# A change to a kernel

A Trainium2 kernel in Tile. Each change is traced through the code before it is run; then its result is given, and at the end why.

## The inputs

From the reference program:

~~~python
D_MODEL = 1024
BATCH = 1
SEQ = 512
DEPTH = 2
GRID_W = 64
CTX_LEN = 256
CHUNK = 128
A_GROUPS = 4
A_W = D_MODEL // 2
A_GROUP_DIM = A_W // A_GROUPS
B_HEAD_DIM = 64
B_W = D_MODEL // 2
B_HEADS = B_W // B_HEAD_DIM
WIN_H = 8
WIN_W = 16
MIX_IN = 2 * A_W + 3 * B_W
MIX_OUT = A_W + B_W
CONV_K = 31
CONV_W = D_MODEL
FFN = 4 * D_MODEL
N_EVEN = (DEPTH + 1) // 2
N_ODD = DEPTH // 2
EPS = 1e-6
NEG = -1e30
kernel_name = "hybrid_gmlp_natten_conformer_dit"
_drawn_inputs = setup_inputs
def setup_inputs(seed: int = 0) -> dict:
    key = jax.random.key(seed)
    ks = jax.random.split(key, 24)
    f32 = jnp.float32
    nrm = lambda k, shape, s: jax.random.normal(k, shape, f32) * s
    D = D_MODEL
    return {
        "x": nrm(ks[0], (BATCH, SEQ, D), 1.0),
        "c": nrm(ks[1], (BATCH, D), 1.0),
        "ctx": nrm(ks[2], (BATCH, CTX_LEN, D), 1.0),
        "c_ctx": nrm(ks[3], (D,), 1.0),
        "w_mod": nrm(ks[4], (DEPTH, D, 6 * D), 0.5 * D ** -0.5),
        "b_mod": nrm(ks[5], (DEPTH, 6 * D), 0.02),
        "norm_g": 1.0 + nrm(ks[6], (DEPTH, 2, D), 0.05),
        "w_in": nrm(ks[7], (N_EVEN, D, MIX_IN), D ** -0.5),
        "w_out": nrm(ks[8], (N_EVEN, MIX_OUT, D), MIX_OUT ** -0.5),
        "ln_v_g": 1.0 + nrm(ks[9], (N_EVEN, A_W), 0.05),
        "w_sp": nrm(ks[10], (N_EVEN, A_GROUPS, CHUNK, CHUNK), CHUNK ** -0.5),
        "b_sp": 1.0 + nrm(ks[11], (N_EVEN, A_GROUPS, CHUNK), 0.1),
        "rpb": nrm(ks[12], (N_EVEN, B_HEADS, 2 * WIN_H - 1, 2 * WIN_W - 1), 0.1),
        "w_pw1": nrm(ks[13], (N_ODD, D, 2 * CONV_W), D ** -0.5),
        "b_pw1": nrm(ks[14], (N_ODD, 2 * CONV_W), 0.02),
        "w_dw": nrm(ks[15], (N_ODD, CONV_K, CONV_W), CONV_K ** -0.5),
        "b_dw": nrm(ks[16], (N_ODD, CONV_W), 0.02),
        "ln_c_g": 1.0 + nrm(ks[17], (N_ODD, CONV_W), 0.05),
        "ln_c_b": nrm(ks[18], (N_ODD, CONV_W), 0.02),
        "w_pw2": nrm(ks[19], (N_ODD, CONV_W, D), CONV_W ** -0.5),
        "b_pw2": nrm(ks[20], (N_ODD, D), 0.02),
        "w_ff1": nrm(ks[21], (DEPTH, D, FFN), D ** -0.5),
        "w_ff2": nrm(ks[22], (DEPTH, FFN, D), FFN ** -0.5),
        "final_g": 1.0 + nrm(ks[23], (D,), 0.05),
    }
def setup_inputs(seed=0):
    import zlib
    import numpy as np
    out = dict(_drawn_inputs(seed))
    spreads = {}
    factors = {'ctx': 129.424,
     'ln_v_g': 7.194,
     'b_sp': 3.472,
     'rpb': 52.464,
     'b_pw1': 8.0,
     'b_dw': 8.0,
     'ln_c_g': 6.062,
     'ln_c_b': 28.23,
     'b_pw2': 8.0,
     'c_ctx': 8.0}
    for name, (base, spread) in spreads.items():
        noise = np.random.default_rng([zlib.crc32(name.encode()), seed]).standard_normal(out[name].shape)
        drawn = base * np.exp(spread * noise) if base else spread * noise
        out[name] = __import__('jax').numpy.asarray(drawn.astype(out[name].dtype))
    for name, factor in factors.items():
        out[name] = (out[name] * factor).astype(out[name].dtype)
    return out
~~~

## The kernel

This version passes the check below. Parts that the changes do not touch are left out, as marked.

~~~python
import math
from collections import deque
from contextlib import ExitStack
import numpy as np
import concourse.bass as bass
import concourse.tile as tile
from concourse import mybir
from concourse._compat import with_exitstack
F32 = mybir.dt.float32
F32R = mybir.dt.float32r
AF = mybir.ActivationFunctionType
ALU = mybir.AluOpType
AX = mybir.AxisListType
P = 128
D = 1024
KC = D // P
T = 512
TC = 256
H = T // 2
EPS = 1e-6
NEG = -1e30
CONV_K = 31
PAD = CONV_K // 2
VECTOR_CONV = (1, 2)
V_BMOD = 0
V_NG = V_BMOD + 96
V_FG = V_NG + 32
V_LNV = V_FG + 8
V_BPW1 = V_LNV + 4
V_WDW = V_BPW1 + 16
V_BDW = V_WDW + 8 * CONV_K
V_LCG = V_BDW + 8
V_LCB = V_LCG + 8
V_BPW2 = V_LCB + 8
NV = V_BPW2 + 8
C_ID = 0
C_HEAD = C_ID + P
C_TAP = C_HEAD + 2
C_MASK = C_TAP + 32
NC_ = C_MASK + 3 * 256
KSTART = [0, 8, 24, 32]
KKIND = [0, 1, 1, 2]
@with_exitstack
def body(ctx: ExitStack, tc: tile.TileContext, I: dict, out: bass.AP):
# ... lines 45 to 47 left out
    cp = ctx.enter_context(tc.tile_pool(name="consts", bufs=1))
    wp = ctx.enter_context(tc.tile_pool(name="weights", bufs=1))
    bp = ctx.enter_context(tc.tile_pool(name="blocks", bufs=1))
    pp = ctx.enter_context(tc.tile_pool(name="psum", bufs=8, space=bass.MemoryType.PSUM))
    uid = [0]
    def nm(s):
        uid[0] += 1
        return f"{s}_{uid[0]}"
    def bank():
        return pp.tile([P, 512], F32, tag="ps", name=nm("ps"))
    def blk(dt=F32, s="b"):
        return bp.tile([P, 512], dt, tag="blk", name=nm(s), bufs=18)
    def slot(dt=F32, cols=512, s="t"):
        return bp.tile([P, cols], dt, tag="tmp", name=nm(s), bufs=6)
    def small(cols=8, s="sm"):
        return bp.tile([P, cols], F32, tag="small", name=nm(s), bufs=24)
    HALVES = [(0, H), (H, T)]
    def mm3(ps, w, a, first, last):
        pe.matmul(ps, w[0], a[0], start=first, stop=False)
        pe.matmul(ps, w[1], a[0], start=False, stop=False)
        pe.matmul(ps, w[0], a[1], start=False, stop=last)
    def split(hi, lo, src, e=None, el=None):
        (e or act.copy)(hi, src)
        (el or dve).tensor_tensor(lo, src, hi.bitcast(F32), op=ALU.subtract)
    class Pieces:
        def __init__(self, parts):
            self.parts = parts
        def __getitem__(self, at):
            _, k, c = at
            return self.parts[k // 2][:, k % 2, c]
    class Weights:
        def __init__(self, srcs):
            self.srcs = srcs
            self.raws, self.his, self.extra = {}, {}, {}
            self.loaded = self.cut = self.used = self.freed = 0
        def load(self):
            n = self.loaded
            if n >= len(self.srcs):
                return
            self.loaded += 1
            t = wp.tile([P, KC, 256], F32, tag="raw", name=nm("raw"), bufs=2)
            sync.dma_start(t, self.srcs[n].rearrange("p (k c) -> p k c", c=256))
            self.raws[n] = t
        def piece(self, i, q, el=None):
            if q == 0:
                if i in self.extra:
                    parts = self.extra[i]()
                else:
                    hl = [wp.tile([P, KC, 256], F32R, tag=t, name=nm(t), bufs=2) for t in ("whi", "wlo")]
# ... lines 97 to 105 left out
        def pieces(self, n=1, el=None):
            for _ in range(n):
                i, q = divmod(self.cut, 4)
                held = sum(t not in self.extra for t in range(self.freed, i))
                if i >= self.loaded or (held > 1 and i not in self.extra):
                    return
                self.piece(i, q, el)
        def use(self):
            i = self.used
            self.used += 1
            while self.cut < 4 * (i + 1):
                before = self.cut
                self.pieces()
                assert self.cut > before
            return self.his.pop(i)
        def free(self):
            self.freed += 1
# ... lines 123 to 131 left out
    W = Weights([w_in[i] for i in (4, 5, 8, 9, 6, 7, 2, 3, 0, 1)] + [I["w_out"][i] for i in range(4)]
                + ff_srcs[0] + [I["w_pw1"][i] for i in range(8)] + [I["w_pw2"][i] for i in range(4)]
                + ff_srcs[1])
    aux = deque()
    def work(us):
        while aux and us > 0:
            queue = aux[0]
            cost, go = queue.popleft()
            go()
            us -= cost
            if not queue:
                aux.popleft()
            elif len(aux) > 1:
                aux[0], aux[1] = aux[1], aux[0]
    def steps(m, w, c, acts, evac, t0=0, t1=T, ks=range(KC), every=2):
        ks = list(ks)
        ps = bank()[:, : t1 - t0]
        for n, k in enumerate(ks):
            mm3(ps, (w[0][:, k, c : c + P], w[1][:, k, c : c + P]),
                (acts[k][0][:, t0:t1], acts[k][1][:, t0:t1]), n == 0, n == len(ks) - 1)
            if n % every == every - 1 and n < len(ks) - 1:
                yield
        run(evac(m, ps, t0, t1))
        yield
    def run(gen):
        for _ in gen or ():
            pass
    def together(ms, acts, evac, t0=0, t1=T, ks=range(KC), hook=None):
        ks = list(ks)
        pss = [bank()[:, : t1 - t0] for _ in ms]
        for n, k in enumerate(ks):
            a = acts[k][0][:, t0:t1], acts[k][1][:, t0:t1]
            for (m, w, c), ps in zip(ms, pss):
                pe.matmul(ps, w[0][:, k, c : c + P], a[0], start=n == 0, stop=False)
                pe.matmul(ps, w[1][:, k, c : c + P], a[0], start=False, stop=False)
            for (m, w, c), ps in zip(ms, pss):
                pe.matmul(ps, w[0][:, k, c : c + P], a[1], start=False, stop=n == len(ks) - 1)
            if hook:
                hook(n)
        return [lambda m=m, ps=ps: evac(m, ps, t0, t1) for (m, w, c), ps in zip(ms, pss)]
    def chunk(m, w, c, acts, evac, us, ks=range(KC), t0=0, t1=T, np_=2, el=None):
        ks = list(ks)
        ps = bank()[:, : t1 - t0]
        for n, k in enumerate(ks):
            mm3(ps, (w[0][:, k, c : c + P], w[1][:, k, c : c + P]),
                (acts[k][0][:, t0:t1], acts[k][1][:, t0:t1]), n == 0, n == len(ks) - 1)
        W.pieces(np_, el)
        work(us)
        run(evac(m, ps, t0, t1))
    ma = ExitStack()
    mpa = ma.enter_context(tc.tile_pool(name="mixer_a", bufs=1))
    def aslot(dt=F32, s="a"):
        return mpa.tile([P, 512], dt, tag="ablk", name=nm(s), bufs=12)
# ... lines 185 to 192 left out
    sp = st.enter_context(tc.tile_pool(name="start", bufs=1))
    wmA = []
    def graw():
        return wp.tile([P, 2048], F32, tag="graw", name=nm("graw"), bufs=1)
    def load_wmA(i):
        w = graw() if i == 0 else sp.tile([P, 2048], F32, name=f"wmA{i}")
        sync.dma_start(w, I["wmA"][i])
        wmA.append(w.rearrange("p (k n) -> p k n", k=4))
    vec = cp.tile([P, NV], F32, name="vec")
    sync.dma_start(vec, I["vec"])
    kon = cp.tile([P, NC_], F32, name="kon")
# ... lines 204 to 213 left out
    ones = cp.tile([P, P], F32, name="ones")
    pool.memset(ones, 1.0)
    epsc = cp.tile([P, 1], F32, name="epsc")
    pool.memset(epsc, EPS)
    expo = cp.tile([P, 16], F32, name="expo")
    pool.memset(expo, -0.5)
    def vcol(base, i, n=1):
        return vec[:, base + i : base + i + n]
    def preload(func):
        act.activation(small(1, "pre"), epsc, func)
    mods = {}
    class SumSq:
        def __init__(self, e=None):
            self.acc = self.late = None
            self.e = e or dve
        def add(self, src, t0, t1):
            if self.acc is None:
                self.acc = blk(s="acc")
                self.done = 0
            if self.done < t1:
# ... lines 234 to 241 left out
        def flush(self):
            if self.late:
                sq, t0, t1 = self.late
                self.e.tensor_tensor(self.acc[:, t0:t1], self.acc[:, t0:t1], sq, op=ALU.add)
                self.late = None
        def total(self, t0, t1):
            self.flush()
            self.ps = bank()[:, : t1 - t0]
            pe.matmul(self.ps, ones, self.acc[:, t0:t1], start=True, stop=True)
        def rstd(self, t0, t1):
            r = slot(cols=t1 - t0, s="rstd")
            act.activation(r, self.ps, AF.Sqrt, bias=epsc, scale=1.0 / D)
            dve.reciprocal(r, r)
            return r
    def gain(norm, s):
        t = small(8, "gs")
        dve.scalar_tensor_tensor(t, s, 1.0, vcol(V_NG, norm * 8, 8), op0=ALU.add, op1=ALU.mult)
        return t
# ... lines 260 to 271 left out
            def low(t=t, sh=sh, hi=hi, lo=lo, k=k):
                if alt(k):
                    pool.tensor_tensor(lo, t, hi.bitcast(F32), op=ALU.subtract)
                else:
                    dve.scalar_tensor_tensor(lo, t, sh, hi.bitcast(F32), op0=ALU.add, op1=ALU.subtract)
# ... lines 277 to 279 left out
    def pair(s="h"):
        return blk(F32R, s + "hi"), blk(F32R, s + "lo")
    sc = blk(s="sc")[:, : KC * 32].rearrange("p (k m) -> p k m", m=32)
    act.activation(sc, cc, AF.Silu)
    ss = SumSq()
# ... lines 285 to 291 left out
        before = sq
    preload(AF.Sqrt)
    cB = cp.tile([P, D], F32, name="cB")
# ... lines 295 to 298 left out
    def silu_rows(i):
        ps = bank()
        pe.matmul(ps, ones, dgs[i], start=True, stop=True)
        return ps
    modA, gsA = [], []
    def mod_products(f):
# ... lines 305 to 318 left out
        m = cp.tile([P, 2, 2, 2], F32, name=f"modA{f}")
        gs = cp.tile([P, 2, 2], F32, name=f"gsA{f}")
# ... lines 321 to 328 left out
    def colA(v, k):
        f, j = divmod(k, 2)
        return gsA[f][:, v, j : j + 1], modA[f][:, v, 0, j : j + 1]
    h = [pair() for _ in range(KC)]
    q0 = [bank() for _ in range(4)]
    def first_products(ks, ns=range(4)):
        for k in ks:
            for n in ns:
                w, c = wqk[n // 2], (n % 2) * P
                mm3(q0[n], (w[0][:, k, c : c + P], w[1][:, k, c : c + P]), h[k], k == 0, k == KC - 1)
    def first_operand(f):
        run(modulate([(x0[k], *colA(0, k), h[k][0], h[k][1]) for k in (2 * f, 2 * f + 1)], r0, lambda k: False))
    pbs = {}
    pm = mod_products(0)
# ... lines 343 to 393 left out
    for l, q in gemv_srcs:
        mods[(l, q)] = cp.tile([P, 8], F32, name=f"mod{l}{q}")
# ... lines 396 to 398 left out
    def gemv_load(i):
        if i < 40:
            if gpool[0] and i % 2:
                t = gpool[0].tile([P, 2048], F32, tag="graw2", name=nm("graw2"), bufs=1)
            else:
                t = graw()
            sync.dma_start(t, I["wmB"][i])
            gemv_tile[i] = t
    def gemv(j):
        i, e = divmod(j, 2)
        l, q = gemv_srcs[j // 8]
        wv = gemv_tile[i][:, e * D : (e + 1) * D]
        dve.tensor_tensor_reduce(
            out=wv, in0=wv, in1=cB, scale=1.0, scalar=vcol(V_BMOD, l * 48 + q * 8 + j % 8),
            op0=ALU.mult, op1=ALU.add, accum_out=mods[(l, q)][:, j % 8 : j % 8 + 1])
        if e:
            del gemv_tile[i]
            while gpool[1] < (i + 3 if gpool[0] else i + 2):
                gemv_load(gpool[1])
                gpool[1] += 1
    def queue_gemv(j0, j1):
        jobs = [(1.2, lambda j=j: gemv(j)) for j in range(j0, j1)]
        if aux:
            aux[0].extend(jobs)
        else:
            aux.append(deque(jobs))
    mix = ExitStack()
    mp = mix.enter_context(tc.tile_pool(name="mixer", bufs=1))
    def mslot(dt=F32, s="m"):
        return mp.tile([P, 512], dt, tag="mblk", name=nm(s), bufs=8)
    def perm(t):
        return t.rearrange("p (b r c) -> p r b c", b=8, r=8)
    def tok(t):
        return t.rearrange("p (r b c) -> p r b c", b=8, r=8)
    q_s, k_s, v_s = {}, {}, {}
    def evac_qk(m, ps, t0, t1):
        kind, p_ = m
        if kind == "q":
            t = slot(s="qt")
            act.activation(perm(t), tok(ps), AF.Copy, scale=0.125)
            pr = (aslot(F32R, "qh"), aslot(F32R, "ql"))
            split(pr[0], pr[1], t, dve.tensor_copy)
            q_s[p_] = pr
        else:
            t = slot(s="kt")
            act.copy(perm(t), tok(ps))
            pr = tuple(mp.tile([P, T + TC], F32R, tag="keys", name=nm(n), bufs=4) for n in ("kh", "kl"))
            split(pr[0][:, :T], pr[1][:, :T], t, dve.tensor_copy)
            k_s[p_] = pr
    def first_v():
        ts = [mp.tile([P, 512], F32R, tag="s", name=nm("w3"), bufs=4) for _ in range(4)]
        lo = wp.tile([P, 2048], F32R, tag="graw", name=nm("w3"), bufs=1)
        return [[t.rearrange("p (k c) -> p k c", c=256) for t in
                 (ts if e == 0 else [lo[:, 512 * q : 512 * q + 512] for q in range(4)])] for e in range(2)]
    W.extra[2] = first_v
    W.pieces(4, pool)
    first_products((6, 7))
    cs = SumSq()
    for k in range(KC):
        cs.add(ctile[k], 0, TC)
    cs.total(0, TC)
    rc = cs.rstd(0, TC)
    hc = []
    for k in range(KC):
        t = mslot(F32R, "hc")
        hc.append((t[:, :TC], t[:, TC:]))
    run(modulate([(ctile[k], *colA(1, k), hc[k][0], hc[k][1]) for k in range(KC)], rc, lambda k: k % 2 == 1))
    preload(AF.Exp)
    for n in range(4):
        evac_qk(("qk"[n % 2], n // 2), q0[n], 0, T)
    def ctx_k(p_, w, c):
        ps = bank()[:, :TC]
        for k in range(KC):
            mm3(ps, (w[0][:, k, c : c + P], w[1][:, k, c : c + P]), hc[k], k == 0, k == KC - 1)
            if k == 3:
                yield
        hi, lo = (t[:, T:] for t in k_s[p_])
        act.copy(hi, ps)
        dve.tensor_tensor(lo, ps, hi.bitcast(F32), op=ALU.subtract)
        yield
    def turn_v(m, t):
        v = mp.tile([P, 7, P], F32, tag="vtok", name=nm("vtok"), bufs=2)
        pa, pb = bank(), bank()
        for i in range(4):
            pe.transpose(pa[:, i * P : (i + 1) * P], t[:, i * P : (i + 1) * P], ident)
        for i in range(3):
            pe.transpose(pb[:, i * P : (i + 1) * P], t[:, i * P + 64 : (i + 1) * P + 64], ident)
        act.copy(v[:, 0:4, :].rearrange("p a b -> p (a b)"), pa)
        act.copy(v[:, 4:7, :].rearrange("p a b -> p (a b)"), pb[:, : 3 * P])
        v_s[m] = v
    later = deque()
    def evac_v(m, ps, t0, t1):
        t = aslot(s="vt")
        act.copy(perm(t), tok(ps))
        later.append(lambda: turn_v(m, t))
    def do_later():
        while later:
            later.popleft()()
    vc = [mp.tile([P, 512], F32, tag="vc", name=f"vc{i}", bufs=2) for i in range(2)]
    def ctx_v(i, w, n):
        ps = bank()[:, :256]
        for k in range(KC):
            hh, hl = hc[k][0][:, n * P : (n + 1) * P], hc[k][1][:, n * P : (n + 1) * P]
            pe.matmul(ps, hh, w[0][:, k, :], start=k == 0, stop=False)
            pe.matmul(ps, hl, w[0][:, k, :], start=False, stop=False)
            pe.matmul(ps, hh, w[1][:, k, :], start=False, stop=k == KC - 1)
            if k == 3:
                yield
        act.copy(vc[n][:, i * 256 : (i + 1) * 256], ps)
        yield
    def ctx_first():
        for i in range(2):
            yield from ctx_k(i, wqk[i], P)
            W.free()
    def values(i, between=tuple):
        w = W.use()
        for e in range(2):
            yield from steps(2 * i + e, w, e * P, h, evac_v)
        yield from between()
        yield from ctx_v(i, w, 0)
        yield from ctx_v(i, w, 1)
        W.free()
        if i == 0:
            do_later()
    def project(p_):
        w = W.use()
        yield from steps(("q", p_), w, 0, h, evac_qk)
        yield from steps(("k", p_), w, P, h, evac_qk)
        yield from ctx_k(p_, w, P)
        W.free()
    biases = mp.tile([P, 13, 256], F32, name="biases")
    pool.memset(biases[:, 12, :], 0.0)
    def load_bias(hd):
        rows = mp.tile([P, 280], F32, tag="rows", name=nm("rows"), bufs=2)
        src = I["rpb"]
        for b in range(2):
            sync.dma_start(
                rows[64 * b : 64 * b + 64, :265],
                bass.AP(src.tensor, src.offset + (7 - hd) * 465 + 8 * b, [[31, 8], [1, 8], [1, 265]]))
        return rows
    def head_bias(hd, rows):
        bt = biases[:, 3 * (hd % 4) : 3 * (hd % 4) + 3, :]
        for kind, sh in enumerate((0, -8, -16)):
            for b in range(2):
                o = 264 - 16 - sh - 16 * b
                back = bass.AP(rows.tensor, rows.offset + o, [rows.ap[0], [-8, 2], [-31, 8], [-1, 8]])
                dve.tensor_tensor(
                    bt[:, kind, 128 * b : 128 * b + 128].rearrange("p (b r c) -> p b r c", r=8, c=8),
                    back,
                    kon[:, C_MASK + kind * 256 + 128 * b : C_MASK + kind * 256 + 128 * b + 128].rearrange(
                        "p (b r c) -> p b r c", r=8, c=8),
                    op=ALU.add)
    gmv = mp.tile([P, 4, 4, 2], F32, name="gmv")
    gn, sg = {}, {}
    def gelu2(dst, ps, n):
        t = slot(cols=n, s="gelu")
        act.activation(t, ps, AF.Square, scale=math.sqrt(0.044715))
        dve.scalar_tensor_tensor(t, t, 1.0, ps, op0=ALU.add, op1=ALU.mult)
        act.activation(t, t, AF.Tanh, scale=math.sqrt(2.0 / math.pi))
        dve.scalar_tensor_tensor(dst, t, 1.0, ps, op0=ALU.add, op1=ALU.mult)
    def gate(i):
        w = W.use()
        for n in range(4):
            ps = bank()[:, :256]
            for k in range(KC):
                hh, hl = h[k][0][:, n * P : (n + 1) * P], h[k][1][:, n * P : (n + 1) * P]
                pe.matmul(ps, hh, w[0][:, k, :], start=k == 0, stop=False)
                pe.matmul(ps, hl, w[0][:, k, :], start=False, stop=False)
                pe.matmul(ps, hh, w[1][:, k, :], start=False, stop=k == KC - 1)
                if k == 3:
                    yield
            if i == 0:
                gn[n] = mslot(s="gn")
            gt = gn[n][:, i * 256 : (i + 1) * 256]
            gelu2(gt, ps, 256)
            for e in range(2):
                bs = small(6, "bs")
                dve.bn_stats(bs, gt[:, e * P : (e + 1) * P])
                dve.bn_aggr(gmv[:, n, 2 * i + e, :], bs)
            yield
        W.free()
    def gate_norm(i):
        sd = small(8, "gsd")
        dve.tensor_scalar(sd.rearrange("p (n e) -> p n e", e=2), gmv[:, :, 2 * i : 2 * i + 2, 1], 4 * EPS, None, op0=ALU.add)
        pool.tensor_tensor(sd, sd, expo[:, :8], op=ALU.pow)
        for n in range(4):
            for e in range(2):
                g = 2 * i + e
                (dve if i else pool).tensor_scalar(gn[n][:, g * P : (g + 1) * P], gn[n][:, g * P : (g + 1) * P],
                                  gmv[:, n, g, 0:1], sd[:, 2 * n + e : 2 * n + e + 1],
                                  op0=ALU.subtract, op1=ALU.mult)
    def spatial(gs):
        for g in gs:
            ps = bank()
            for n in range(4):
                pe.matmul(ps[:, n * P : (n + 1) * P], gn[n][:, g * P : (g + 1) * P], gate_in["wsp"][:, g, :],
                          start=True, stop=True)
            sg[g] = aslot(s="sg")
            dve.scalar_tensor_tensor(
                sg[g].rearrange("p (n q) -> p n q", q=P), ps.rearrange("p (n q) -> p n q", q=P),
                vcol(V_LNV, g), gate_in["bsp"][:, g : g + 1, :].to_broadcast([P, 4, P]), op0=ALU.mult, op1=ALU.add)
            yield
    def evac_u(m, ps, t0, t1):
        u = slot(s="u")
        gelu2(u, ps, T)
        dve.scalar_tensor_tensor(sg[m], sg[m], 0.5, u, op0=ALU.mult, op1=ALU.mult)
    def content():
        w = W.use()
        yield from steps(0, w, 0, h, evac_u)
        yield from spatial((2, 3))
        yield from steps(1, w, P, h, evac_u)
        W.free()
    units = [(p_, j) for p_ in range(4) for j in range(4)]
    sm, pts, po, yb, tot = {}, {}, {}, {}, {}
    def scores(u):
        p_, j = units[u]
        b0 = KSTART[j] // 8
        if j == 0:
            tot[p_] = mp.tile([P, 8], F32, tag="tot", name=nm("tot"), bufs=2)
        def keys(i, e):
            t = k_s[p_][i][64 * e : 64 * e + 64, :]
            return bass.AP(t.tensor, t.offset + b0 * 64, [t.ap[0], [T - b0 * 64, 2], [1, 256]])
        pss = [bank() for e in range(2)]
        for n, (a, b) in enumerate(((0, 0), (0, 1), (1, 0))):
            for e in range(2):
                pe.matmul(pss[e].rearrange("p (a b) -> p a b", b=256),
                          q_s[p_][a][64 * e : 64 * e + 64, j * P : (j + 1) * P], keys(b, e),
                          start=n == 0, stop=n == 2)
        res = []
        for e in range(2):
            hd = 2 * p_ + e
            s = mp.tile([P, 512], F32, tag="s", name=nm("s"), bufs=4)
            t = small(4, "st")
            kind = 3 * (hd % 4) + KKIND[j]
            dve.tensor_tensor_reduce(
                out=s.rearrange("p (a b) -> p a b", b=256), in0=pss[e].rearrange("p (a b) -> p a b", b=256),
                in1=biases[:, kind : 13 : 12 - kind, :], scale=-1.0, scalar=3e38,
                op0=ALU.add, op1=ALU.min, accum_out=t[:, 0:1])
            act.activation(s, s, AF.Exp, bias=t[:, 0:1], scale=-1.0, accum_out=tot[p_][:, 4 * e + j : 4 * e + j + 1])
            res.append(s)
        sm[u] = res
    def turn(u):
        pts[u] = []
        p_, j = units[u]
        if j == 3:
            dve.reciprocal(tot[p_], tot[p_])
        for e in range(2):
            s = sm[u][e]
            pt = bank()
            for i in range(4):
                pe.transpose(pt[:, i * P : (i + 1) * P], s[:, i * P : (i + 1) * P], ident)
            t = mp.tile([P, 512], F32, tag="pt", name=nm("pt"), bufs=2)
            act.copy(t, pt)
            pts[u].append(t)
        del sm[u]
    def weigh(u):
        p_, j = units[u]
        if j == 0:
            po[p_] = bank()
        b0 = KSTART[j] // 8
        i0 = b0 // 2 if b0 % 2 == 0 else 4 + b0 // 2
        for i in range(4):
            for e in range(2):
                hd = 2 * p_ + e
                lv = v_s[p_][:, i0 + i, e * 64 : e * 64 + 64] if i < 2 else vc[i - 2][:, hd * 64 : hd * 64 + 64]
                pe.matmul(po[p_][e * 64 : e * 64 + 64, j * P : (j + 1) * P], lv,
                          pts[u][e][:, i * P : (i + 1) * P], start=i == 0, stop=i == 3)
        del pts[u]
        if j == 3:
            pr = bank()
            for i in range(4):
                for e in range(2):
                    pe.matmul(pr[64 * e : 64 * e + 64, i * P : (i + 1) * P],
                              tot[p_][:, 4 * e + i : 4 * e + i + 1].to_broadcast([P, 64]), ident,
                              start=True, stop=True)
            rs = slot(s="rs")
            act.copy(rs, pr)
            b = aslot(s="yb")
            dve.tensor_tensor(tok(b), perm(po[p_]), perm(rs), op=ALU.mult)
            yb[p_] = b
    rows = {hd: load_bias(hd) for hd in range(2)}
    for n, _ in enumerate(values(0, ctx_first)):
        if n in (6, 8):
            head_bias(n // 2 - 3, rows.pop(n // 2 - 3))
        if n > 7:
            W.pieces(1, pool)
    gemv_load(0)
    queue_gemv(0, 24)
    gate_in = {}
    def filling():
        yield from values(1)
        yield from project(2)
        yield from project(3)
        for name, s in (("bsp", I["b_sp"].partition_broadcast(P)), ("wsp", I["w_spT"])):
            gate_in[name] = mslot(s=name).rearrange("p (g q) -> p g q", q=P)
            sync.dma_start(gate_in[name], s)
        yield from gate(0)
        gate_norm(0)
        yield from gate(1)
        gate_norm(1)
        yield from spatial((0, 1))
        yield from content()
    fill = filling()
    nfill = [0]
    def more(n):
        for _ in range(n):
            if next(fill, 1) is None:
                nfill[0] += 1
            W.pieces(1, pool)
    NU = len(units)
    for u in range(NU):
        p_, j = units[u]
        if p_ < 3 and j in (0, 1):
            rows[2 * p_ + 2 + j] = load_bias(2 * p_ + 2 + j)
        scores(u)
        more(1)
        if u >= 2:
            weigh(u - 2)
        more(1)
        p_, j = units[u]
        if u >= 1:
            turn(u - 1)
        if p_ < 3 and j in (2, 3):
            head_bias(2 * p_ + j, rows.pop(2 * p_ + j))
        more(1)
        work(1 if u in (10, 11) else 2 if u < 13 else 0)
        if u in (7, 11):
            later.popleft()()
        if u >= 8:
            more(1)
    weigh(NU - 2)
    turn(NU - 1)
    more(2)
    weigh(NU - 1)
    more(100)
    y = {}
    def operand(k):
        y[k] = pair(s="y")
        split(y[k][0], y[k][1], yb[k - 4] if k > 3 else sg[k], el=pool if k % 2 else dve)
    w = W.use()
    evs = together([(2, w, 0), (3, w, P)], h, evac_u, hook=lambda n: operand((4, 5, 6, 7, 0, 1)[n - 1]) if 0 < n < 7 else None)
    W.free()
    ev = iter(evs)
    next(ev)()
    W.pieces(1, pool)
    operand(2)
    W.pieces(1, pool)
    next(ev)()
    W.pieces(1, pool)
    operand(3)
    mix.close()
    ma.close()
    xp = ctx.enter_context(tc.tile_pool(name="stream", bufs=1))
    x = xp.tile([P, KC, T], F32, name="x")
    for i in range(2):
        sync.dma_start(x[:, 4 * i : 4 * i + 4, :], I["xT"][:, 4 * i : 4 * i + 4, :])
    def residual(gate, ss):
        def evac(m, ps, t0, t1):
            dve.scalar_tensor_tensor(x[:, m, t0:t1], ps, gate[:, m : m + 1], x[:, m, t0:t1],
                                     op0=ALU.mult, op1=ALU.add)
            if ss is not None:
                ss.add(x[:, m, t0:t1], t0, t1)
        return evac
    def norm_between(acts, evac, ss, norm, l, qs, qc, evac_next, ids, third, ks=range(KC),
                     between=lambda: None, staged=True):
        (a0, a1), (b0, b1) = HALVES
        hs = [pair() for _ in range(KC)]
        W.extra[W.used + 2] = third
        w = W.use()
        for i in range(2):
            chunk(4 + i, w, i * P, acts, evac, 0, ks, np_=4, el="both")
        W.free()
        gs = gain(norm, mods[(l, qc)])
        sh = mods[(l, qs)]
        w = W.use()
        def halves(t0, t1, r):
            return modulate([(x[:, k, t0:t1], gs[:, k : k + 1], sh[:, k : k + 1],
                              hs[k][0][:, t0:t1], hs[k][1][:, t0:t1]) for k in range(KC)], r,
                            lambda k: k % 2 == 1)
        def go(gen, n=1):
            for _ in range(n):
                next(gen, None)
        chunk(6, w, 0, acts, evac, 0, ks, a0, a1, 3, "both")
        seven = together([(7, w, P)], acts, evac, a0, a1, ks)[0]
        seven()
        W.pieces(1, pool)
        box = {}
        def hook(n):
            if n == 4:
                ss.total(a0, a1)
                box["a"] = halves(a0, a1, ss.rstd(a0, a1))
        six = together([(6, w, 0)], acts, evac, b0, b1, ks, hook)[0]
        ma_ = box["a"]
        go(ma_)
        six()
        go(ma_)
        seven = together([(7, w, P)], acts, evac, b0, b1, ks)[0]
        W.free()
        go(ma_, 2)
        seven()
        between()
        go(ma_)
        v0 = W.use()
        v1 = W.use()
        four = [(m, v, c) for m, v, c in zip(ids, (v0, v0, v1, v1), (0, P, 0, P))]
        def hook(n):
            if n == 1:
                ss.flush()
            if n == 3:
                ss.total(b0, b1)
                box["b"] = halves(b0, b1, ss.rstd(b0, b1))
            go(ma_)
            if n > 3:
                go(box["b"])
        ea = together(four, hs, evac_next, a0, a1, hook=hook)
        parts = []
        def hook(n):
            if n < 4 and staged:
                if n == 0:
                    parts.extend(e() for e in ea)
                for e in parts:
                    go(e)
            elif n < 4:
                ea[n]()
            go(box["b"])
            if n > 3:
                W.pieces(1, "both")
        eb = together(four, hs, evac_next, b0, b1, hook=hook)
        W.free()
        W.free()
        for e in eb:
            run(e())
            W.pieces(1)
        return hs
    preload(AF.Sqrt)
    ss = SumSq()
    order = [4, 5, 6, 7, 0, 1, 2, 3]
    res = residual(mods[(0, 2)], ss)
    w = W.use()
    evs = together([(0, w, 0), (1, w, P)], y, res, ks=order, hook=lambda n: W.pieces(n % 2, "both"))
    W.free()
    for e in evs:
        e()
    w = W.use()
    for i in range(2):
        chunk(2 + i, w, i * P, y, res, 0, order, el="both")
    W.free()
    def mlp(l, lead, us, tail):
        ff = ExitStack()
        if not l:
            gpool[0] = gs_.enter_context(tc.tile_pool(name="graw2", bufs=1))
        fp = ff.enter_context(tc.tile_pool(name=f"hidden{l}", bufs=1))
        ss = SumSq()
        hid, zbuf = {}, {}
        def evac1(m, ps, t0, t1):
            if m not in hid:
                hid[m] = tuple(fp.tile([P, T], F32R, tag="hid", name=nm("hid"), bufs=32) for _ in range(2))
            hi, lo = hid[m][0][:, t0:t1], hid[m][1][:, t0:t1]
            if t1 - t0 < T:
                if (m[1] % 2, t0) not in zbuf:
                    zbuf[m[1] % 2, t0] = fp.tile([P, T], F32, tag="hid", name=nm("z"), bufs=32)
                z = zbuf[m[1] % 2, t0][:, m[1] // 2 * H : m[1] // 2 * H + H]
            else:
                z = slot(s="z")
            act.activation(z, ps, AF.Relu)
            yield
            dve.tensor_tensor(z, z, z, op=ALU.mult)
            yield
            act.copy(hi, z)
            yield
            dve.tensor_tensor(lo, z, hi.bitcast(F32), op=ALU.subtract)
        def third():
            ts = [[fp.tile([P, T], F32R, tag="hid", name=nm("w3"), bufs=32) for _ in range(2)] for _ in range(4)]
            return [[t[e].rearrange("p (k c) -> p k c", c=256) for t in ts] for e in range(2)]
        h = lead(evac1, [(0, i) for i in range(4)], third)
        def ff1(g, i):
            w = W.use()
            for e in range(2):
                chunk((g, 2 * i + e), w, e * P, h, evac1, us)
            W.free()
        def ff2(g, i):
            acts = [hid[(g, k)] for k in range(KC)]
            w = W.use()
            ev = residual(mods[(l, 5)], ss if g == 3 else None)
            for e in range(2):
                chunk(2 * i + e, w, e * P, acts, ev, us)
            W.free()
        ff1(0, 2)
        ff1(0, 3)
        for g in range(1, 4):
            ff1(g, 0)
            n2 = 4 if g < 3 else 3
            for i in range(n2):
                ff2(g - 1, i)
            for i in range(1, 4):
                ff1(g, i)
            for i in range(n2, 4):
                ff2(g - 1, i)
        for i in range(2):
            ff2(3, i)
        r = tail([hid[(3, k)] for k in range(KC)], residual(mods[(l, 5)], ss), ss, ff, third)
        return r
    queue_gemv(24, 80)
    def free_gemv():
        ts = [wp.tile([P, 2048], F32R, tag="graw", name=nm("w3"), bufs=1),
              gpool[0].tile([P, 2048], F32R, tag="graw2", name=nm("w3"), bufs=1)]
        return [[t[:, 512 * q : 512 * q + 512].rearrange("p (k c) -> p k c", c=256) for q in range(4)]
                for t in ts]
    TP = T + 2 * PAD + 1
    cv = {}
    def conv_begin():
        conv = ExitStack()
        vp = conv.enter_context(tc.tile_pool(name="conv", bufs=1))
        cv["stack"], cv["vp"] = conv, vp
        wq = vp.tile([P, KC, 32], F32, name="wq")
        sync.dma_start(wq, I["w_taps"])
        cv["wq"] = wq
        cv["matrices"] = {}
        cv["y"], cv["g"], cv["y4"] = {}, {}, {}
    def evac_glu(m, ps, t0, t1):
        kind, c = m
        if kind == "g":
            sg = slot(cols=t1 - t0, s="sg")
            act.activation(sg, ps, AF.Sigmoid, bias=vcol(V_BPW1, 8 + c))
            cv["g"][c, t0] = sg
            return
        vp = cv["vp"]
        if c not in cv["y"]:
            yt = vp.tile([P, TP], F32, tag="ypad", name=nm("ypad"), bufs=6)
            pool.memset(yt[:, :PAD], 0.0)
            pool.memset(yt[:, PAD + T :], 0.0)
            cv["y"][c] = yt
        yt = cv["y"][c]
        dve.scalar_tensor_tensor(yt[:, PAD + t0 : PAD + t1], ps, vcol(V_BPW1, c), cv["g"].pop((c, t0)),
                                 op0=ALU.add, op1=ALU.mult)
        if t1 < T:
            return
        z = vp.tile([P, T], F32, name=nm("zc"), tag="zc", bufs=8)
        zs[c] = z
        if c in VECTOR_CONV:
            def tap(k):
                if k == 0:
                    dve.tensor_scalar(z, yt[:, 0:T], vcol(V_WDW, c * CONV_K), vcol(V_BDW, c),
                                      op0=ALU.mult, op1=ALU.add)
                else:
                    dve.scalar_tensor_tensor(z, yt[:, k : k + T], vcol(V_WDW, c * CONV_K + k), z,
                                             op0=ALU.mult, op1=ALU.add)
            jobs = [(0.7, lambda k=k: tap(k)) for k in range(CONV_K)]
            aux.append(deque(jobs + [(1.8, lambda: take(c))]))
        else:
            for g in range(4):
                y4 = vp.tile([P, T + 28], F32, tag="y4", name=nm("y4"), bufs=12)
                for u in range(4):
                    to, of = y4[32 * u : 32 * u + 32], yt[32 * g : 32 * g + 32, u : u + T + 28]
                    if c == 7 and 4 * g + u > 9:
                        act.copy(to, of)
                    else:
# ... lines 956 to 958 left out
    def conv_weights(c):
        n = (len(cv["matrices"]) - (7 in cv["matrices"])) % 2
        wd = cB if c == 7 else cv["wd"][:, n * 1024 : n * 1024 + 1024]
        wd = cv["matrices"][c] = wd.rearrange("p (a b) -> p a b", b=32)
        pool.tensor_tensor(
            wd, kon[:, C_TAP : C_TAP + 32].unsqueeze(1).to_broadcast([P, 32, 32]),
            cv["wq"][:, c].unsqueeze(2).to_broadcast([P, 32, 32]), op=ALU.mult)
    def conv_steps(c, t0, t1, stops=()):
        wd = cv["matrices"][c]
        ps = bank()[:, : t1 - t0]
        for k in range(8):
            if k in stops:
                yield
            for g in range(4):
                pe.matmul(ps[32 * g : 32 * g + 32, :], wd[:, g * 8 + k, :],
                          cv["y4"][c, g][:, 4 * k + t0 : 4 * k + t1], start=k == 0, stop=k == 7)
        act.activation(zs[c][:, t0:t1], ps, AF.Identity, bias=vcol(V_BDW, c))
        yield
    def conv_pe(c, t0=0, t1=T):
        run(conv_steps(c, t0, t1))
    def colsum(ps, t):
        pe.matmul(ps, ones, t, start=True, stop=True)
# ... lines 981 to 993 left out
    def conv_module(h):
        vp = cv["vp"]
        cv["sums"] = tuple(vp.tile([P, T], F32, name=nm("lsum")) for _ in range(2))
        cv["begun"] = False
        (a0, a1), (b0, b1) = HALVES
        def glu(c):
            w = W.use()
            chunk(("g", c), w, 0, h, evac_glu, 4.0)
            chunk(("a", c), w, P, h, evac_glu, 4.0)
            W.free()
# ... lines 1004 to 1008 left out
        def biased(ms):
            for m in ms:
                act.activation(x[:, m, :], x[:, m, :], AF.Identity, bias=bg[:, m : m + 1])
# ... lines 1012 to 1019 left out
        cv["m0"] = vp.tile([P, T], F32, name="m0")
# ... lines 1021 to 1036 left out
        preload(AF.Silu)
        work(100)
        conv_pe(5, b0, b1)
        take(5)
# ... lines 1041 to 1045 left out
        def sums(t0, t1):
            ps = bank()[:, :4]
            for i in range(4):
                b = t0 + i % 2 * P
                pe.matmul(ps[:, i : i + 1], (lsum, lsq)[i // 2][:, b : b + P], ones[:, :1], start=True, stop=True)
            q = small(8, "q")
            dve.tensor_scalar(q[:, 0:4], ps, 1.0 / D, None, op0=ALU.mult)
            dve.tensor_tensor(q[:, 4:6], q[:, 0:2], q[:, 0:2], op=ALU.mult)
            dve.scalar_tensor_tensor(q[:, 4:6], q[:, 2:4], EPS, q[:, 4:6], op0=ALU.add, op1=ALU.subtract)
            pool.tensor_tensor(q[:, 2:4], q[:, 4:6], expo[:, :2], op=ALU.pow)
            stat[t0] = q, vp.tile([P, T], F32, tag="mur", name=nm("mur"), bufs=2), bank()
        def stats(t0, n):
            q, r, ps = stat[t0]
            for i in (2 * n, 2 * n + 1):
                pe.matmul(ps[:, i * P : (i + 1) * P], q[:, i : i + 1].to_broadcast([P, P]), ident,
                          start=True, stop=True)
            act.copy(r[:, n * H : n * H + H], ps[:, n * H : n * H + H])
# ... lines 1063 to 1077 left out
        def go(gen, n=1):
            for _ in range(n):
                next(gen, None)
# ... lines 1081 to 1102 left out
        def hook(n):
            go(na)
            if n == 2:
                sums(b0, b1)
            if n == 3:
                stats(b0, 0)
            if n == 4:
                stats(b0, 1)
                cv["nb"] = normed(b0, b1)
            if n > 4:
                go(cv["nb"])
# ... lines 1114 to 1120 left out
        preload(AF.Sqrt)
        evB = together(four, ch, evac, b0, b1, hook=lambda n: W.pieces(1, "both") if n > 3 else None)
        W.free()
        W.free()
# ... lines 1125 to 1128 left out
    def lead0(evac, ids, third):
        return norm_between(y, res, ss, 1, 0, 3, 4, evac, ids, third, order)
    def tail0(acts, ev, ss, ff, third):
        while aux:
            work(1)
        def between():
            ff.close()
            conv_begin()
        return norm_between(acts, ev, ss, 2, 1, 0, 1, evac_glu, [("g", 0), ("a", 0), ("g", 1), ("a", 1)],
                            free_gemv, between=between, staged=False)
    h = mlp(0, lead0, 1.2, tail0)
    ch, ev, ssc = conv_module(h)
    def lead1(evac, ids, third):
        return norm_between(ch, ev, ssc, 3, 1, 3, 4, evac, ids, third)
    def tail1(acts, ev, ss, ff, third):
        (a0, a1), (b0, b1) = HALVES
        oa, ob = (wp.tile([P, KC, H], F32, tag="raw", name=nm("o"), bufs=2) for _ in range(2))
        def gained(ks, o=ob, t0=b0, t1=b1):
            for k in ks:
                act.activation(o[:, k, :], x[:, k, t0:t1], AF.Copy, scale=vcol(V_FG, k))
        def finish(ks, r):
            for k in ks:
                dve.scalar_tensor_tensor(oa[:, k, :], x[:, k, a0:a1], vcol(V_FG, k), r, op0=ALU.mult, op1=ALU.mult)
            sync.dma_start(out[:, ks[0] : ks[-1] + 1, a0:a1], oa[:, ks[0] : ks[-1] + 1, :])
# ... lines 1153 to 1159 left out
        gained((6, 7), oa, a0, a1)
        four = together([(4, w, 0)], acts, ev, b0, b1, hook=lambda n: ss.total(a0, a1) if n == 5 else None)[0]
        four()
        r = ss.rstd(a0, a1)
        finish((0, 1, 2), r)
        gained((4,))
        chunk(5, w, P, acts, ev, 0, t0=b0, t1=b1)
# ... lines 1167 to 1198 left out
def _layout(inp):
    g = {k: np.asarray(v) for k, v in inp.items()}
    f = np.float32
    def cols(v):
        return v.reshape(-1, P).T
    def wt(w):
        k, n = w.shape
        return w.reshape(k // P, P, n // 256, 256).transpose(2, 1, 0, 3).reshape(n // 256, P, (k // P) * 256)
# ... lines 1207 to 1236 left out
    kon[:, C_TAP : C_TAP + 32] = np.tile(np.eye(32), (4, 1))
# ... lines 1238 to 1254 left out
def kernel(**inputs):
# ... lines 1256 to 1259 left out
    for name, a in _layout(inputs).items():
        arrays[f"in_{name}_dram"] = a
        args[name] = nc.dram_tensor(f"in_{name}_dram", a.shape, mybir.dt.from_np(a.dtype), kind="ExternalInput").ap()
    out = nc.dram_tensor("out_0_dram", (P, KC, T), F32, kind="ExternalOutput").ap()
# ... lines 1264 to 1269 left out
~~~

## The check

Each version is built for the chip and then run in the instruction-level simulator with its race detector on. The run must end, and the outputs must be finite and agree with the reference within bounds. A version can fail by a data race, a semaphore race, a deadlock, NaN or inf, wrong values, a read of memory that it has not written, or a refusal by the build. The simulator fills memory that was never written with NaN and refuses most reads of bytes that still belong to an earlier tile. Tile gives a tile its slot at its first write; tiles of one tag take their slots in the order in which the code first writes them, while other ready work may be reordered; a deadlock over slots is found when the kernel is built.

## Change 1, to the kernel above

~~~diff
--- before.py
+++ after.py
@@ -624,6 +624,9 @@
                 pe.matmul(pss[e].rearrange("p (a b) -> p a b", b=256),
                           q_s[p_][a][64 * e : 64 * e + 64, j * P : (j + 1) * P], keys(b, e),
                           start=n == 0, stop=n == 2)
+        return lambda: soften(u, pss)
+    def soften(u, pss):
+        p_, j = units[u]
         res = []
         for e in range(2):
             hd = 2 * p_ + e
@@ -647,7 +650,7 @@
             pt = bank()
             for i in range(4):
                 pe.transpose(pt[:, i * P : (i + 1) * P], s[:, i * P : (i + 1) * P], ident)
-            t = mp.tile([P, 512], F32, tag="pt", name=nm("pt"), bufs=2)
+            t = blk(s="pt") if u % 2 else mp.tile([P, 512], F32, tag="pt", name=nm("pt"), bufs=2)
             act.copy(t, pt)
             pts[u].append(t)
         del sm[u]
@@ -706,29 +709,30 @@
                 nfill[0] += 1
             W.pieces(1, pool)
     NU = len(units)
-    for u in range(NU):
+    for u in range(0, NU, 2):
         p_, j = units[u]
-        if p_ < 3 and j in (0, 1):
-            rows[2 * p_ + 2 + j] = load_bias(2 * p_ + 2 + j)
-        scores(u)
-        more(1)
+        if p_ < 3 and j == 0:
+            for e in range(2):
+                rows[2 * p_ + 2 + e] = load_bias(2 * p_ + 2 + e)
+        left = [scores(u), scores(u + 1)]
         if u >= 2:
             weigh(u - 2)
+            weigh(u - 1)
+        left[0]()
         more(1)
-        p_, j = units[u]
-        if u >= 1:
-            turn(u - 1)
-        if p_ < 3 and j in (2, 3):
-            head_bias(2 * p_ + j, rows.pop(2 * p_ + j))
+        left[1]()
+        more(2 if u < 8 else 3)
+        turn(u)
+        if p_ < 3 and j == 2:
+            for e in range(2):
+                head_bias(2 * p_ + 2 + e, rows.pop(2 * p_ + 2 + e))
         more(1)
-        work(1 if u in (10, 11) else 2 if u < 13 else 0)
-        if u in (7, 11):
+        work(2 if u == 10 else 4 if u < 12 else 0)
+        turn(u + 1)
+        more(2 if u < 8 else 3)
+        if u in (6, 10):
             later.popleft()()
-        if u >= 8:
-            more(1)
     weigh(NU - 2)
-    turn(NU - 1)
-    more(2)
     weigh(NU - 1)
     more(100)
     y = {}
~~~

### Trace

1. The diff, in order.
 - `scores` now returns `lambda: soften(u, pss)`. The bias, min and `Exp` half moves to `soften`. Touched: PSUM tag `ps`, tags `s`, `small`, `tot`.
 - `turn` takes `blk(s="pt")` for odd `u` and tag `pt` (bufs=2) for even `u`.
 - The unit loop steps by 2. `load_bias`, `head_bias`, `weigh`, `turn`, `more`, `work` and `later.popleft()` are regrouped.
 - The tail loses `turn(NU - 1)` and `more(2)`.

2. PSUM banks, 8 slots. Does holding two units of scores overflow them?
 - At u=8, `scores(8)` and `scores(9)` hold 4 banks. `po[1]` holds 1, `weigh(7)` adds `pr`, and a suspended `steps` in `fill` holds 1. That makes 7.
 - At u=2, `weigh(0)` opens `po[0]`: 4 + 1 + 1 = 6.
 - The softens release the score banks before `turn(u)` asks for any, and `turn_v` needs 2 when only `po` and the fill bank may be held.
 - The peak is 7 of 8, so no cycle arises here.

3. Accumulation in `po[p_]`. Two `weigh` calls now run back to back in one bank. Each (j, e) group finishes its four matmuls before the next j starts, and the two e groups write partitions 0-63 and 64-127. The Trainium skill's PSUM page limits the clearing by a first matmul to the bank and the written quadrants, so the groups do not clear each other while open.

4. Tag `s`, bufs=4. `soften(u)` and `soften(u+1)` write 4 tiles. `turn(u)` and `turn(u+1)` read them in the same iteration, before the next softens. `first_v` used these slots for weight 2, which `values(0)` consumed before the loop. Four live at most.

5. Tag `pt` and `blk`.
 - Even units: 2 `pt` tiles, read by `weigh(u)` in the next iteration, ahead of the next `turn`.
 - Odd units: 2 `blk` tiles of [128, 512] F32, the same size as the others under the tag.
 - `h` holds 16 of 18 slots, leaving 2. `sc` and the `acc` tiles have their last readers earlier, as far as the printed lines show.
 - `weigh(15)` comes before `operand` takes `blk` pairs. At hook n=1, h[0] and h[1] are already consumed, so the `y` pairs have slots.

6. Names and operands.
 - `tot[p_]` is created in `scores`, and its columns `4 * e + j` are written by `soften`. `turn(4p+3)` takes the reciprocal after all four j and both e, so all 8 columns exist. tot[2] is first written at u=8, after `weigh(3)` at u=4 released tot[0].
 - `load_bias` at j=0 loads heads 2p+2 and 2p+3; `head_bias` at j=2 pops the same keys. Heads 2, 3 are built at u=2 and read from unit 4 on. The bias slots of heads 4, 5 equal those of 0, 1, and units 0-3 have finished by u=6.

7. Does the fill generator still deliver in time?
 - Advances per pair are 6 for u<8 and 8 afterwards, the same totals as 3 and 4 per unit.
 - `values(1)` takes 12 yields, `project(2)` ends at 22 and `project(3)` at 32.
 - 24 advances precede `scores(8)`; 40 precede `scores(12)`.
 - k_s[2] is written at advance 20, in iteration u=6, after `scores(3)`. k_s[3] comes at advance 30, in iteration u=8, after `scores(7)`.
 - `later` gains its two entries at advances 4 and 8. Pops at u=6 and u=10 follow the last `weigh` on v_s[0] and v_s[1] (u=4, u=8) and precede `weigh(8)` (u=10) and `weigh(12)` (u=14).
 - Each `more` step still pairs one `next` with one `W.pieces`, so the weight sequence is unchanged; `more(100)` absorbs the removed `more(2)`.

8. Does the regrouped `work` still run every queued job? `queue_gemv(0, 24)` queues 24 jobs at cost 1.2, and `while aux and us > 0` pops them.
 - Before: `work(2)` runs 2 jobs (2, then 0.8). For u=0..9 that is 20; u=10 and 11 run 1 each; u=12 runs 2. Total 24.
 - After: `work(4)` runs 4 jobs (4, 2.8, 1.6, 0.4). For u=0,2,4,6,8 that is 20. At u=10 `work(2)` runs 2. At u=12, `4 if u < 12 else 0` gives 0, and u=14 gives 0. Total 22.
 - Jobs j=22 and j=23 stay queued. They write columns 6 and 7 of `mods[gemv_srcs[2]]`.

9. Is anything run before those columns are read?
 - After the loop, `operand` and `together` call no `work`. The residual chunks pass `us` = 0, and `work(0)` runs nothing. `queue_gemv(24, 80)` only extends the same deque.
 - `norm_between`, called through `lead0`, also passes 0 to every `chunk`. The first positive budget is `ff1(0, 2)` with 1.2, after `lead0` has returned.

10. Which tensor is `gemv_srcs[2]`? The list itself is in left-out lines.
 - Eighty jobs at 8 each make ten tensors. Before `ff1`, the printed code reads `mods[(0, 2)]` as the gate, `mods[(0, 3)]` as `sh` and `mods[(0, 4)]` in `gain`.
 - The passing kernel had executed exactly 24 jobs by then, so these three must be the first three sources.
 - Whichever is third, its columns 6 and 7 are consumed: `gain` reads all 8 columns; `sh[:, k : k + 1]` runs to k=7; `gate[:, m : m + 1]` runs to m=7.

11. What do the reads see? `mods` tiles are allocated in `consts` with bufs=1 and filled a column at a time through `accum_out`. The write comes later in the program than the read, so dependency tracking puts the write after the read instead of supplying the value. Those bytes were never written and hold the NaN fill. A NaN gain, shift or gate for chunks 6 and 7 goes through `modulate` or `residual` into `hs` or `x`, then through the contraction in every MLP matmul.

12. Weighing. Bank, slot, key and bias lifetimes all hold. The shortfall of two gemv jobs is independent of schedule and deterministic. Its root is a read of unwritten columns; as the memory carries the NaN fill and belongs to no earlier tile, the forecast is that it shows first as NaN on the way, with a reported unwritten read as the near alternative.

Verdict before the run: it produces NaN or inf (chance of passing: 4 in 100).

### Result

The version read memory that it had not written, or went out of bounds.

~~~text
RuntimeError: Attempt to read data for sbuf tensor mod04_416 (id: 92) accessed memory that's partially uninitialized
~~~

## Trying a fix

Steps 8 to 11 found it: `work` runs 22 of 24 jobs. `mod04` (id 92) is `mods[(0, 4)]`, whose columns 6 and 7 `gain` reads unwritten. The repair must run both jobs inside the loop; `work` at u=12 is where the change dropped them.

~~~diff
--- before.py
+++ after.py
@@ -728,5 +728,5 @@
                 head_bias(2 * p_ + 2 + e, rows.pop(2 * p_ + 2 + e))
         more(1)
-        work(2 if u == 10 else 4 if u < 12 else 0)
+        work(4 if u < 10 else 2 if u < 14 else 0)
         turn(u + 1)
         more(2 if u < 8 else 3)
~~~

Five calls of `work(4)` run 20 jobs, and `work(2)` at u=10 and u=12 runs two each, so all 24 finish before `gain`. The deque empties as before the change. No tile or bank is added, and the `graw` loads keep their order. What remains is a second fault that shows only beyond the old stopping point, for example wrong values from the odd units' `blk` tiles or the regrouped attention; the printed lines show none. Chance of passing: 91 in 100.

The patched version passed the check.

The passing run confirms that running all 24 jobs before `gain` cures the fault; the patched version was not run on a chip. The paired loop stays whole, and no order beyond that of the two restored jobs is added. One word is false: "must run both jobs inside the loop". A `work` budget above 1.2 after `more(100)`, before `lead0`, would also fill the columns.

## Why change 1 failed

The deciding rule comes from the code: the columns must be written in program order before `gain`, for Tile orders a later write after the read and does not supply its value. Before the change, budgets of 20 + 1 + 1 + 2 jobs met that rule. A chip would be harmed (not run), because the products come later in the program and `gain` would take whatever bytes lay there.

The trace in hindsight. The trace found the real cause, but its forecast of how it shows was wrong. Step 8 decided it with its count of jobs, and step 9 showed that no budget remained before the reads.

Step 12 is false in "it shows first as NaN on the way": the run stopped on a refused read of uninitialized bytes, which the step held as the near alternative. Step 11's "A NaN gain, shift or gate for chunks 6 and 7 goes through" is false for this run, as the read was refused at the tile itself.

Step 10 rested on the left-out source list and left the third source open among three; the message settles it as `mods[(0, 4)]`. The recounts in step 7 (12, 22 and 32 yields; keys at 20 and 30) hold. The pass of the patched version, with the same regrouping, agrees with the conclusions of steps 2 to 7 in the simulator.

To carry over. When a loop that drains a queue by time budget is regrouped, recount the jobs popped per call, including the overshoot of the last one, and check that, before each reader, the calls have run every job whose result it reads; jobs that are queued for later readers may wait. In this check, expect most reads of unwritten on-chip memory to be refused at the reader, ahead of any NaN; a chip was not run.
